# A change to a kernel

A Trainium2 kernel in Tile. Each change is traced through the code before it is run; then its result is given, and at the end why.

## The inputs

From the reference program:

~~~python
D_MODEL = 1024
BATCH = 1
SEQ = 256
DEPTH = 2
CHUNK = 64
EPS = 1e-6
GMLP_BLOCK = 128
A_HEADS = 4
A_WIDTH = D_MODEL // 2
A_HEAD_DIM = A_WIDTH // A_HEADS
POOL_WINDOWS = (2, 4, 8, 16)
B_GROUPS = len(POOL_WINDOWS)
B_WIDTH = D_MODEL // 2
B_GROUP_DIM = B_WIDTH // B_GROUPS
AB_IN_WIDTH = 2 * A_WIDTH + B_WIDTH
AB_OUT_WIDTH = A_WIDTH + B_WIDTH
RWKV_HEAD_DIM = 64
RWKV_HEADS = D_MODEL // RWKV_HEAD_DIM
DECAY_RANK = max(32, round(1.8 * D_MODEL ** 0.5 / 32) * 32)
AAA_RANK = max(32, round(1.8 * D_MODEL ** 0.5 / 32) * 32)
MV_RANK = max(32, round(1.3 * D_MODEL ** 0.5 / 32) * 32)
GATE_RANK = max(32, round(0.6 * D_MODEL ** 0.8 / 32) * 32)
GN_EPS = 64e-5
FFN_HIDDEN = ((8 * D_MODEL // 3 + 255) // 256) * 256
N_EVEN = (DEPTH + 1) // 2
N_ODD = DEPTH // 2
DEPTH_2 = 1
CONV_DIM = 1024
CONV_KERNEL = 31
N_HEADS = 8
QK_NOPE_DIM = 128
QK_ROPE_DIM = 64
V_HEAD_DIM = 128
Q_LORA_RANK = 384
KV_LORA_RANK = 256
ROPE_THETA = 10000.0
Q_BLOCK = 128
N_BRANCHES = 2
def setup_inputs(seed=0):
    out = dict(first_inputs(seed))
    for name, value in second_inputs(seed + 1).items():
        if name != "x":
            out[name + "_2"] = value
    return out
def setup_inputs(seed=0):
    import zlib
    import numpy as np
    out = dict(_drawn_inputs(seed))
    spreads = {}
    factors = {'ffn_norm': 2.889,
     'final_norm': 2.98,
     'sgu_gain': 6.13,
     'rwkv_w1': 8.0,
     'rwkv_w2': 8.0,
     'rwkv_a0': 3.2,
     'rwkv_a1': 3.386,
     'rwkv_a2': 3.439,
     'rwkv_k_k': 3.658,
     'rwkv_ln_w': 3.125,
     'rwkv_ln_b': 6.662,
     'b_ada_2': 3.875,
     'g_pre_mix_2': 7.677,
     'g_post_mix_2': 28.172,
     'g_pre_mlp_2': 24.687,
     'g_post_mlp_2': 30.048,
     'conv_b_2': 64.0,
     'conv_norm_g_2': 44.976,
     'conv_norm_b_2': 200.0,
     'q_norm_g_2': 8.0,
     'kv_norm_g_2': 8.0}
    for name, (base, spread) in spreads.items():
        noise = np.random.default_rng([zlib.crc32(name.encode()), seed]).standard_normal(out[name].shape)
        drawn = base * np.exp(spread * noise) if base else spread * noise
        out[name] = __import__('jax').numpy.asarray(drawn.astype(out[name].dtype))
    for name, factor in factors.items():
        out[name] = (out[name] * factor).astype(out[name].dtype)
    return out
~~~

## The kernel

This version passes the check below. Parts that the changes do not touch are left out, as marked.

~~~python
import math
from contextlib import ExitStack
import numpy as np
import concourse.bass as bass
import concourse.tile as tile
from concourse import mybir
F32 = mybir.dt.float32
F32R = mybir.dt.float32r
BF16 = mybir.dt.bfloat16
I32 = mybir.dt.int32
U32 = mybir.dt.uint32
AF = mybir.ActivationFunctionType
ALU = mybir.AluOpType
AX = mybir.AxisListType
P = 128
T = 256
D = 1024
KD = 8
NF = 22
NM = 32
CHT = 8
# ... lines 22 to 45 left out
    ("conv_w", 248),
]
_o = 0
for _n, _c in _PVL:
    PV[_n] = _o
    _o += _c
# ... lines 52 to 58 stand in the diff
for _n, _c in _CL:
    CST[_n] = _o
    _o += _c
NCST = _o
def consts():
    c = np.zeros((P, NCST), np.float32)
    def put(n, a):
        c[:, CST[n]:CST[n] + a.shape[1]] = a
    p = np.arange(P)
    put("ident", np.eye(P, dtype=np.float32))
    put("ones", np.ones((P, P), np.float32))
    put("bones", (p[:, None] // 64 == p[None, :] // 64).astype(np.float32))
    put("onec", np.full((P, 1), 1.0, np.float32))
# ... lines 72 to 81 stand in the diff
    r = np.ones((P, 256), np.float32)
    r[:, ::64] = 0.0
    put("reset", r)
    pm = np.zeros((P, P), np.float32)
    for m in range(P):
        if m % 64 < 32:
# ... lines 88 to 90 left out
    put("perm", pm)
    put("cmask", np.where(p[:, None] >= p[None, :], 0.0, -1e30).astype(np.float32))
    return c
def pool_counts():
    t = np.arange(16)
    return np.concatenate(
        [np.float32(w) / np.minimum(t + 1, w).astype(np.float32) for w in (2, 4, 8, 16)]
    ).astype(np.float32)[None, :]
def w_block(inputs, src):
    if isinstance(src[0], tuple):
        return np.hstack([w_block(inputs, part)[:, 0:64] for part in src])
    name, layer, r0, nr, rpad, segs = src
    w = inputs[name]
    w = w[layer]
    out = np.zeros((P, P), np.float32)
    o = 0
    for c0, n in segs:
        for q in (rpad if isinstance(rpad, tuple) else (rpad,)) if c0 is not None else ():
# ... lines 109 to 113 left out
class Weights:
# ... lines 115 to 131 left out
    def load_to(self, c):
        while self.nload <= min(c, NCH - 1):
            for _ in self.load():
                pass
    def split(self, parts=1):
# ... lines 137 to 142 left out
        hi = self.hp.tile([P, CHT * P], F32R, tag="hi", name="hi")
        lo = self.hp.tile([P, CHT * P], F32R, tag="lo", name="lo")
# ... lines 145 to 148 left out
        for i in range(parts):
            s = slice(i * n, (i + 1) * n)
            self.nc.scalar.activation(out=hi[:, s], in_=raw[:, s], func=AF.Copy)
            eng.tensor_tensor(out=lo[:, s], in0=raw[:, s], in1=hi[:, s].bitcast(F32), op=ALU.subtract)
            yield
        self.hl[c] = (hi, lo)
        self.nsplit += 1
    def split_to(self, pos):
        last = min(pos, NTILES - 1) // CHT
        while self.nsplit <= last:
            self.load_to(self.nsplit + self.ahead)
            for _ in self.split():
# ... lines 161 to 175 left out
    def take(self, srcs):
# ... lines 177 to 181 left out
        hi, lo = self.hl[q]
# ... lines 183 to 193 left out
        t = self.k.mp.tile([P, 512], F32, tag="sq" if self.parts else "acc", name="sq", bufs=2)
# ... lines 195 to 209 left out
class Kern:
    def __init__(self, ctx, tc, io, stop=None, dbg=None):
# ... lines 212 to 214 left out
        self.cp = self.pool("cst", 1)
        self.rawp = self.pool("raw", 4)
        self.hlp = self.pool("hl", 4)
        self.xp = self.pool("x", 1)
        self.mp = self.pool("mid", 3)
        self.tp = self.pool("tiny", 3)
        self.ps = self.pool("ps", 8, space=bass.MemoryType.PSUM)
        self.sp = None
        self.ws = Weights(self.nc, io["w"], self.rawp, self.hlp)
# ... lines 224 to 228 left out
    def pool(self, name, bufs, ctx=None, **k):
        return (ctx or self.ctx).enter_context(self.tc.tile_pool(name=name, bufs=bufs, **k))
    def phase(self, bufs, mids):
# ... lines 232 to 234 left out
        self.sp = self.pool(f"phase{self.nph}", bufs, ctx, reuse_waits="tile")
        return ctx
    def after(self, n, fn):
        self.later.append([n, fn])
# ... lines 239 to 257 left out
    def slot(self, name, shape=(P, KD, T), dt=F32):
        return self.sp.tile(list(shape), dt, tag="s", name=name)
    def mid(self, name, shape=(P, 512), dt=F32):
        return self.sp.tile(list(shape), dt, tag="m", name=name, bufs=self.nmid)
    def tiny(self, name, shape, dt=F32, tag="t", bufs=None):
        return self.tp.tile(list(shape), dt, tag=tag, name=name, bufs=bufs)
    def bank(self, name="ps", shape=(P, 512), dt=F32):
        return self.ps.tile(list(shape), dt, tag="ps", name=name)
    def pv(self, n, j=0, w=1):
        return self.pvt[:, PV[n] + j:PV[n] + j + w]
    def cst(self, n, w):
        return self.cstt[:, CST[n]:CST[n] + w]
    def tt(self, out, a, b, op):
        self.nc.vector.tensor_tensor(out=out, in0=a, in1=b, op=op)
    def stt(self, out, a, s, b, op0, op1, **k):
        self.nc.vector.scalar_tensor_tensor(out=out, in0=a, scalar=s, in1=b, op0=op0, op1=op1, **k)
    def ts(self, out, a, s1, s2, op0, op1=None):
        if op1 is None:
            self.nc.vector.tensor_scalar(out=out, in0=a, scalar1=s1, scalar2=None, op0=op0)
        else:
            self.nc.vector.tensor_scalar(out=out, in0=a, scalar1=s1, scalar2=s2, op0=op0, op1=op1)
    def act(self, out, a, f, **k):
        self.nc.scalar.activation(out=out, in_=a, func=f, **k)
    def mm(self, out, lhsT, rhs, start=True, stop=True):
# ... lines 282 to 289 stand in the diff
        self.act(self.tiny("wa", [P, 1], tag="n2m"), z[:, 0:1], AF.Copy)
        ps = self.bank("warm")
        for _ in range(10):
            self.mm(ps, z[:, 0:P], z)
    def busy(self, n):
        o = self.cst("ones", 128).bitcast(BF16)
# ... lines 296 to 301 stand in the diff
    def mm3(self, out, w, x, first, last):
        (wh, wl), (xh, xl) = w, x
        self.mm(out, wh, xh, first, False)
        self.mm(out, wh, xl, False, False)
        self.mm(out, wl, xh, False, last)
    def gemm(self, X, ks, banks, epi, kouter=2):
        i = 0
        if kouter:
            grp = banks[:kouter]
            pss = [self.bank() for _ in grp]
            for ki, k in enumerate(ks):
                for b, ps in zip(grp, pss):
                    for j, src in enumerate(b):
                        w = self.ws.take([src(k)])
                        self.mm3(ps[:, j * T:(j + 1) * T], w, X(k), ki == 0 and j == 0, ki == len(ks) - 1)
            for ps in pss:
                epi(i, ps)
                i += 1
        for b in banks[kouter:]:
            ps = self.bank()
            for j, src in enumerate(b):
                for ki, k in enumerate(ks):
                    w = self.ws.take([src(k)])
                    self.mm3(ps[:, j * T:(j + 1) * T], w, X(k), ki == 0 and j == 0, ki == len(ks) - 1)
            epi(i, ps)
            i += 1
    def mm3_tok(self, pss, w, x, first, last, halves=(0, 1)):
        (wh, wl), (xh, xl) = w, x
        for tt in halves:
            s = slice(tt * P, (tt + 1) * P)
            self.mm(pss[tt], xh[:, s], wh, first, False)
            self.mm(pss[tt], xh[:, s], wl, False, False)
            self.mm(pss[tt], xl[:, s], wh, False, last)
    def gemm_tok(self, X, ks, srcs, epi):
        pss = [self.bank() for _ in range(2)]
        for ki, k in enumerate(ks):
            self.mm3_tok(pss, self.ws.take(srcs(k)), X(k), ki == 0, ki == len(ks) - 1)
        for tt in range(2):
            epi(tt, pss[tt])
    def rsqrt(self, m, shape, tag, idle=False, rows=slice(0, P)):
        n = 2
        t = self.tiny("rs_t", shape, tag=tag + "t", bufs=n)[rows]
        y = self.tiny("rs_y", shape, tag=tag + "y", bufs=n + 1)[rows]
        p = self.tp.tile(list(shape[:1]) + [16], F32, tag="rsp", name="rs_p", bufs=4)[rows, 0:shape[1]]
        self.ts(t.bitcast(U32), m.bitcast(U32), 1, None, ALU.logical_shift_right)
        self.ts(y.bitcast(I32), t.bitcast(I32), -1.0, RS_MAGIC, ALU.mult, ALU.add)
        if self.ws.share or idle:
# ... lines 349 to 353 left out
            self.ts(p, t, 0.375, -1.25, ALU.mult, ALU.add)
# ... lines 355 to 369 left out
    def table(self, f, last):
        self.act(self.tiny("wa", [P, 1], tag="n2m"), last, f, scale=0.0)
    def rsqrt_act(self, m, shape, tag):
        s = self.tiny("rs_t", shape, tag=tag + "t", bufs=2)
        y = self.tiny("rs_y", shape, tag=tag + "y", bufs=3)
        self.act(s, m, AF.Sqrt)
        self.nc.vector.reciprocal(out=y, in_=s)
# ... lines 377 to 381 left out
        ps = self.bank("sums")
# ... lines 383 to 388 left out
    def rstd(self, ps, width, eps, idle=False):
# ... lines 390 to 396 left out
        for tt in range(2):
# ... lines 398 to 402 left out
        ps = self.bank("bcps")
# ... lines 404 to 409 left out
    def split(self, hi, lo, x, scale=None):
# ... lines 411 to 413 left out
        self.act(hi, x, AF.Identity, scale=col)
        self.stt(lo, x, col, hi.bitcast(F32), ALU.mult, ALU.subtract)
    def rb(self, bc, n=2):
# ... lines 417 to 439 left out
    def main_x(self, n=T):
        return (self.xp.tile([P, KD, n], F32R, tag="xh", name="xh"),
                self.xp.tile([P, KD, n], F32R, tag="xl", name="xl"))
# ... lines 443 to 448 left out
    def gemm_fold(self, xs, srcs):
        pss = [self.bank("fold") for _ in srcs]
# ... lines 451 to 455 left out
    def ffn(self, layer, xs, sums, nxt):
        xh, xl = xs
# ... lines 458 to 491 left out
    def mixer(self, xs, sums, nxt):
        nc = self.nc
        xh, xl = xs
        X = lambda k: (xh[:, k, :], xl[:, k, :])
# ... lines 496 to 530 left out
        ss = self.tiny("ss", [P, 2], tag="vss")
# ... lines 532 to 535 left out
        psb, psv = [self.bank() for _ in range(2)], [self.bank() for _ in range(2)]
# ... lines 537 to 589 left out
        self.gemm(X, range(KD), [[lambda k, m=m: win(k, m) for m in (2 * j, 2 * j + 1)] for j in range(2)], epi_u, kouter=0)
# ... lines 591 to 601 left out
    def rwkv(self, sums, nxt):
# ... lines 603 to 607 left out
        pair = lambda name: sp.tile([P, 4112], F32, tag="pair", name=name, bufs=2)
# ... lines 609 to 644 left out
        di = lambda ms: eg[ms.start // 4][:, 2048:3072].rearrange("p (a t) -> p a t", a=4)[:, ms.start % 4:ms.start % 4 + 2, :]
        ddg = [e[:, 3072:4112].rearrange("p (m c t) -> p m c t", m=4, c=4) for e in eg]
        dd = lambda ms: ddg[ms.start // 4][:, ms.start % 4:ms.start % 4 + 2]
        two = lambda j: slice(2 * j, 2 * j + 2)
        X2 = self.sp.tile([P, 2, T], F32R, tag="gs", name="X2", bufs=1)
        def low_rank():
            z = self.mid("z", (P, 2, T))
            self.tt(z, psw.rearrange("p (x t) -> p x t", x=2), self.rb(bcs), ALU.mult)
            self.tt(z[:, 0, 1:T], z[:, 0, 1:T], z[:, 1, 0:T - 1], ALU.add)
            up = slice(64, 128)
            self.act(z[up, 1, :], z[0:64, 0, :], AF.Tanh)
            for i in range(2):
                v = z[up, 1 - i, :]
                hi = self.sp.tile([P, T], F32R, tag="tb", name="tb", bufs=2)
                self.act(hi[up, :], v, AF.Copy)
                self.act(X2[0:64, i, :], v, AF.Copy)
                self.tt(X2[up, i, :], v, hi[up, :].bitcast(F32), ALU.subtract)
        def decay_rate(i, j):
# ... lines 663 to 671 left out
            if i == 0:
                o = flat(S(two(j)))
                self.ts(o, o, 1.0, None, ALU.add)
        def run_sums(j):
            for m in range(2):
                o = S(two(j))[:, m, :]
                nc.vector.tensor_tensor_scan(out=o, data0=self.cst("reset", 256), data1=o,
                                             initial=0.0, op0=ALU.mult, op1=ALU.add)
        hb = self.tiny("hb", [P, 3, KD], tag="hb", bufs=1)
        w0h, a0h = hb[:, 0, :], hb[:, 1, :]
        self.ts(hb[:, 0:2, :].rearrange("p a k -> p (a k)"), self.pv("w0", 0, 16), 0.5, None, ALU.mult)
        ka, ika = hb[:, 2, :], self.tiny("ika", [P, KD], tag="ika")
        self.ts(ka, self.pv("k_a", 0, 8), 0.5, None, ALU.mult)
        self.ts(ika, self.pv("k_a", 0, 8), -0.5, 1.0, ALU.mult, ALU.add)
        xr = self.main_x()
        xk = self.slot("xk")
        psr = [self.bank("r") for _ in range(4)]
        ws.share = 0.0
        for k in range(KD):
            hn_tile(k)
            t = self.mid("xm", (P, T))
# ... lines 693 to 710 left out
        BK = [self.slot("BK", (P, 4, 4, 2, 64)) for _ in range(2)]
        AR = [self.slot("AR", (P, 4, 4, 2, 64)) for _ in range(2)]
        rk = self.slot("rk")
        c4 = lambda ap: ap.rearrange("p a (c t) -> p a c t", c=4)
        arv = lambda X, j, x: X[j // 2][:, 2 * j % 4:2 * j % 4 + 2, :, x, :]
        dC = self.tiny("dC", [P, KD, 4], tag="dC")
        def decays(j):
            ms = two(j)
            nc.vector.memset(dd(ms)[:, :, :, 0:1], 1.0)
            self.act(dd(ms)[:, :, :, 1:65], c4(S(ms)), AF.Exp, scale=-0.5 * DEC)
            self.act(flat(di(ms)), flat(S(ms)), AF.Exp, scale=0.5 * DEC)
            self.tt(arv(AR, j, 1), psr[j].rearrange("p (a c t) -> p a c t", a=2, c=4), dd(ms)[:, :, :, 1:65], ALU.mult)
            for m in range(2):
                self.act(rk[:, 2 * j + m, :], half(psr[j], m), AF.Copy, scale=self.pv("r_k", 2 * j + m))
# ... lines 725 to 731 stand in the diff
            for m in range(2):
                self.act(kku[:, m, :], half(ps, m), AF.Copy, scale=self.pv("k_k", 2 * j + m))
            for m in range(2):
                self.act(u[:, m, :], av(ms)[:, m, :], AF.Identity, scale=ka[:, 2 * j + m:2 * j + m + 1],
                         bias=ika[:, 2 * j + m:2 * j + m + 1])
            sq = self.mid("sqk", (P, 2, T))
            self.act(flat(sq), flat(kku), AF.Square)
            self.stt(arv(AR, j, 0), c4(kku), -1.0, dd(ms)[:, :, :, 0:64], ALU.mult, ALU.mult)
            t, kp = self.mid("t", (P, 2, T)), self.mid("kp", (P, 2, T))
            self.stt(t, av(ms), 1.0, kku, ALU.add, ALU.mult)
            self.tt(arv(BK, j, 0), c4(t), c4(di(ms)), ALU.mult)
            self.tt(flat(kp), ps, flat(u), ALU.mult)
            self.tt(arv(BK, j, 1), c4(kp), c4(di(ms)), ALU.mult)
# ... lines 745 to 765 stand in the diff
        def key_half(g, between):
            pss = [self.bank("k") for _ in range(2)]
            for kk in range(4):
                w = ws.take_whole([full("rwkv_w_k", 0, k, m * P) for k in (2 * kk, 2 * kk + 1) for m in range(4 * g, 4 * g + 4)])
                for i, k in enumerate((2 * kk, 2 * kk + 1)):
                    for m in range(4):
                        self.mm(half(pss[m // 2], m), w[4 * i + m], xk[:, k, :], k == 0 and m % 2 == 0, k == KD - 1)
                between(kk)
            psk[2 * g], psk[2 * g + 1] = pss
        def between0(kk):
            decays(kk)
# ... lines 777 to 783 stand in the diff
            for i in range(4):
                for par in range(2):
                    q = slice(64 * par, 64 * par + 64)
# ... lines 787 to 793 stand in the diff
        def by_tokens(g, cs):
            for c in cs:
                ps = self.bank("bkt")
                for i in range(4):
# ... lines 798 to 814 stand in the diff
            ps = self.bank("cf")
# ... lines 816 to 825 stand in the diff
                            cf[:, tt, 8:16].unsqueeze(2).to_broadcast([P, 8, 64]), ALU.mult)
                    continue
# ... lines 828 to 839 stand in the diff
            n, w = 31 - s, s + 1
            t = sp.tile([P, T], F32, tag="tb", name="tb", bufs=2)
            tv = t[:, 0:n * w].rearrange("p (a b) -> p a b", a=n)
            h = [(0, n)] if n * w < 100 else [(0, n // 2), (n // 2, n)]
            for a, b in h:
                self.tt(tv[:, a:b, :], Ab[:, s + 1 + a:s + 1 + b, s:s + 1].to_broadcast([P, b - a, w]),
                        Xb[:, s:s + 1, 0:w].to_broadcast([P, b - a, w]), ALU.mult)
            for a, b in h:
                o = Xb[:, s + 1 + a:s + 1 + b, 0:w]
# ... lines 849 to 862 left out
        psv = [[None, None] for _ in range(2)]
        def values(n):
            for tt in range(2):
                psv[tt][n] = self.bank("v")
            for k in range(KD):
# ... lines 868 to 870 left out
                for tt in range(2):
                    self.mm(psv[tt][n], xv[:, k, tt * P:(tt + 1) * P], wt[:, 512 * (k % 2):512 * (k % 2) + 512], k == 0, k == KD - 1)
# ... lines 873 to 885 left out
        ABX = self.slot("ABX", (P, 2, 32, 32))
        Ab, Xb = ABX[:, 0], ABX[:, 1]
        nc.gpsimd.memset(Xb, 0.0)
        v0, v1, ga = values(0), values(1), gates()
        next(v0)
        for j in (2, 3):
            sqs[j] = keys(j)
        next(v0)
        by_problems(0)
        next(v0)
        scores(0, 1)
# ... lines 897 to 911 stand in the diff
            psg = next(ga)
        gm = self.mid("gm")
        gmt = gm[:, 0:448].rearrange("p (t c) -> p t c", t=2)
        self.act(gmt[:, :, 0:P], psg[:, 0:320].rearrange("p (t c) -> p t c", t=2)[:, :, 0:P], AF.Tanh, scale=0.5)
        for tt in range(2):
            self.act(gmt[:, tt, P:224].rearrange("p (a b) -> p a b", a=3),
                     psg[:, tt * 160 + P:tt * 160 + 160].unsqueeze(1).to_broadcast([P, 3, 32]), AF.Tanh, scale=0.5)
        self.table(AF.Sqrt, gmt[:, 1, 223:224])
        gh = sp.tile([P, 512], F32R, tag="gs", name="gh", bufs=1)
        gl = self.mp.tile([P, T], F32R, tag="bc", name="gl", bufs=2)
        def gate_turn():
            ps = self.bank("gt")
            for tt in range(2):
                self.tr(ps[:, tt * P:(tt + 1) * P], gmt[:, tt, 0:P], P)
                self.tr(ps[0:96, T + tt * P:T + (tt + 1) * P], gmt[:, tt, P:224], P)
            z = self.mid("gz")
            for q, o in ((slice(0, P), slice(0, T)), (slice(0, 96), slice(T, 2 * T))):
                self.ts(z[q, o], ps[q, o], 0.5, 0.5, ALU.mult, ALU.add)
                self.act(gh[q, o], z[q, o], AF.Copy)
            self.tt(gl, z[:, 0:T], gh[:, 0:T].bitcast(F32), ALU.subtract)
            q, o = slice(32, 64), slice(T, 2 * T)
            self.tt(gh[q, o], z[q, o], gh[q, o].bitcast(F32), ALU.subtract)
        for g in range(2):
            for cs in ((0, 1), (2, 3)):
                next(v0)
# ... lines 937 to 1004 stand in the diff
            heads = lambda ap: ap.rearrange("p (a b) -> p a b", b=64)
            va = self.tiny("va", [P, 16], tag="gv", bufs=2)
            for gs in ((0, 1),) if tt == 0 else ((0,), (1,)):
                o = slice(8 * gs[0], 8 * gs[-1] + 8)
                for g in gs:
                    nc.vector.tensor_reduce(out=va[:, 8 * g:8 * g + 8], in_=heads(sq[g]), axis=AX.X, op=ALU.add)
                self.ts(va[:, o], va[:, o], 1.0 / 64, GN_EPS, ALU.mult, ALU.add)
                rs = self.rsqrt_act(va[:, o], [P, 8 * len(gs)], f"g{8 * len(gs)}")
                for g in gs:
                    yv = heads(yn[tt][:, g * 512:(g + 1) * 512])
                    r = rs[:, 8 * (g - gs[0]):8 * (g - gs[0]) + 8]
                    eng[g].tensor_tensor(out=yv, in0=yv, in1=r.unsqueeze(2).to_broadcast([P, 8, 64]), op=ALU.mult)
        def turn(tt, j):
            ts = slice(tt * P, (tt + 1) * P)
            ps = self.bank("yt")
            for i in range(2):
                m = 2 * j + i
                self.tr(ps[:, i * P:(i + 1) * P], yn[tt][:, m * P:(m + 1) * P], P)
            t = self.mid("yt", (P, 2, P)) if tt == 0 else None
            for i in range(2):
                o, iv, g = rk[:, 2 * j + i, ts], ps[:, i * P:(i + 1) * P], self.pv("ln_w", 2 * j + i)
                if tt == 0:
                    self.act(t[:, i, :], iv, AF.Copy, scale=g)
                else:
                    self.stt(o, iv, g, o, ALU.mult, ALU.add)
            if tt == 0:
                o = rk[:, 2 * j:2 * j + 2, ts]
                nc.gpsimd.tensor_tensor(out=o, in0=o, in1=t, op=ALU.add)
        W = self.xp.tile([P, 16, 64], F32, tag="xh", name="W")
# ... lines 1034 to 1040 stand in the diff
                self.mm(ps[rows(par), vcol(i)], AR[g][rows(par), i, c, x, :], old[rows(par), 4 * g + i, :],
# ... lines 1042 to 1051 stand in the diff
                ov, iv = o[0:64, 8 * g + par:8 * g + 8:2, :], ps[rows(par), 0:256].rearrange("p (a b) -> p a b", a=4)
                if par == 0:
                    nc.vector.tensor_copy(out=ov, in_=iv)
                else:
                    self.act(ov, iv, AF.Copy)
        Wn = removals(0)
        for c in range(4):
            uv = UV[c // 2][:, c % 2, :]
            uvh = uv.rearrange("p (a b) -> p a b", a=16)
            old, st = sts[:, (c + 1) % 2], sts[:, c % 2]
            Wp = Wn
            with self.tc.high_priority():
                for g in range(2):
                    if c:
                        by_state(g, c, 0, Wp[g], old, False)
                    copy_out(W, g, Wp[g])
# ... lines 1068 to 1074 stand in the diff
                    for i, par in ips:
                        self.mm(ps[rows(par), vcol(i)], BK[g][:, i, c, par, :], uv[:, vcol(8 * g + 2 * i + par)])
                    gs4 = slice(4 * g, 4 * g + 4)
                    o, iv = st[:, gs4, :], ps[:, 0:256].rearrange("p (a b) -> p a b", a=4)
                    dcb = dC[:, gs4, c:c + 1].to_broadcast([P, 4, 64])
                    if c:
                        self.tt(o, iv, old[:, gs4, :], ALU.add)
# ... lines 1082 to 1087 stand in the diff
            yh = yn[c // 2].rearrange("p (a b) -> p a b", a=16)
            for g in range(2):
                ps = self.bank("Y")
# ... lines 1091 to 1097 stand in the diff
                    sq = [self.mid("gsq") for _ in range(2)]
                for par in range(2):
                    ov = yh[y0:y0 + 64, 8 * g + par:8 * g + 8:2, :]
                    iv = ps[rows(par), 0:256].rearrange("p (a b) -> p a b", a=4)
                    if par == 0:
                        nc.vector.tensor_copy(out=ov, in_=iv)
# ... lines 1104 to 1110 stand in the diff
                for j in range(4):
                    turn(0, j)
        w0 = ws.take([("rwkv_g2", 0, 0, P, 0, ((m * P, P),)) for m in range(KD)])
        w1 = ws.take([("rwkv_g2", 0, P, 32, (0, 32, 64), ((m * P, P),)) for m in range(KD)])
        nc.gpsimd.tensor_copy(out=w1[0][64:96, :], in_=w1[1][64:96, :])
        gf = [self.bank("g2") for _ in range(4)]
        def gated(j):
            turn(1, j)
            for ms in ((slice(0, 1), slice(1, 2)) if j == 0 else (slice(2 * j, 2 * j + 2),)):
                o = flat(rk[:, ms, :])
                self.tt(o, o, gf[j][:, (ms.start - 2 * j) * T:(ms.stop - 2 * j) * T], ALU.mult)
                self.split(flat(yx[0][:, ms, :]), flat(yx[1][:, ms, :]), o)
        for m in range(KD):
            c = slice(m * P, (m + 1) * P)
# ... lines 1125 to 1130 stand in the diff
        nx = nxt()
        ws.share = 0.0
        self.gemm(XX(yx), range(KD), pairs("rwkv_w_o"), self.residual_epi(*nx))
        return nx
    def ada_setup(self):
        nc = self.nc
        self.cb = self.ap.tile([P, D], F32, tag="cb", name="cb", bufs=1)
        nc.sync.dma_start(out=self.cb, in_=self.io["c"].partition_broadcast(P))
        self.act(self.cb, self.cb, AF.Silu)
        if not hasattr(self, "mod"):
            self.mod = self.cp.tile([P, 48], F32, tag="mod", name="mod")
        def step(j):
            t = self.ap.tile([P, D], F32, tag="ada", name="ada", bufs=2)
# ... lines 1144 to 1146 left out
    def ada_done(self):
        self.tt(self.mod, self.mod, self.pv("b_ada", 0, 48), ALU.add)
        m = self.mod
        gs = self.cp.tile([P, 32], F32, tag="gs", name="gs")
# ... lines 1151 to 1157 left out
    def modulate(self, k, xs, scol, bc, shift):
        t = self.mid("mod", (P, T,), F32)
        xh, xl = xs[0][:, k, 0:T], xs[1][:, k, 0:T]
        self.stt(t, self.h[:, k, :], scol, bc, ALU.mult, ALU.mult)
        self.act(xh, t, AF.Identity, bias=shift[:, k:k + 1])
        self.stt(xl, t, shift[:, k:k + 1], xh.bitcast(F32), ALU.add, ALU.subtract)
    def rope_tables(self):
        nc = self.nc
        pi = self.cst("reset", T).bitcast(I32)
        ang = self.mid("ang", (P, T,), F32)
        nc.vector.tensor_copy(out=ang, in_=pi)
        self.ts(ang, ang, self.cst("invf", 1), None, ALU.mult)
        rope = self.slot("rope", (P, 2, T))
# ... lines 1171 to 1173 left out
        for j, ph in ((0, 0.25), (1, 0.0)):
            k = self.mid("k", (P, T,), F32)
            r = rope[:, j, :]
            self.ts(k, ang, 1.0 / (2.0 * math.pi), ph, ALU.mult, ALU.add)
            self.ts(k, k, MAGIC, MAGIC, ALU.add, ALU.subtract)
# ... lines 1179 to 1182 left out
            if j == 0:
                self.ts(r, r, math.pi / 2, None, ALU.add)
            self.ts(r, r, 3.141592, -3.141592, ALU.min, ALU.max)
# ... lines 1186 to 1188 left out
    def mixer2(self, xs, sums, nxt):
# ... lines 1190 to 1195 left out
        cmask = self.slot("cmask", (P, 2, P), BF16)
        nc.vector.tensor_copy(out=cmask[:, 0, :], in_=self.cst("cmask", 128))
        nc.vector.tensor_copy(out=cmask[:, 1, :], in_=self.cst("ident", 128))
        lat = {}
        def stats():
            ps1, ps2 = sums[0].done(), sums[1].done()
            m = self.tiny("m14", [P, 4], tag="n4m")
            self.ts(m[:, 2:4], ps1[:, 0:2], 1.0 / D, EPS, ALU.mult, ALU.add)
            self.ts(m[:, 0:2], ps2[:, 0:2], 1.0 / D, None, ALU.mult)
# ... lines 1205 to 1216 left out
        X = lambda k: (xs[0][:, k, 0:T], xs[1][:, k, 0:T])
        NFOLD = 3
        pss = self.gemm_fold(xs, [lambda k, m=m, j=j: win(k, j * 1024 + m * P) for m in range(NFOLD) for j in range(2)])
# ... lines 1220 to 1264 left out
        for i, ps in enumerate(pss):
# ... lines 1266 to 1275 left out
        self.gemm(X, range(KD), [[lambda k, c=c: win(k, c) for c in (2048, 2176)],
                                 [lambda k, c=c: win(k, c) for c in (2304, 2432)],
                                 [lambda k: win(k, 2560), kr_src]], epi_lat, kouter=2)
# ... lines 1279 to 1303 left out
        self.gemm(X, range(KD), [[lambda k, m=m: win(k, m * P), lambda k, m=m: win(k, 1024 + m * P)] for m in range(NFOLD, 8)],
                  epi_glu, kouter=0)
# ... lines 1306 to 1308 left out
        def copied(dst, scale=1.0):
            return lambda j, ps: self.act(dst[:, 2 * j:2 * j + 2, :], v2(ps), AF.Copy, scale=scale)
# ... lines 1311 to 1422 left out
        ch, cl = self.new_x("c")
# ... lines 1424 to 1439 left out
        def ln4():
            rb = self.bcast(ln["r"])
            for j in range(4):
                ms = slice(2 * j, 2 * j + 2)
# ... lines 1444 to 1459 left out
        def epi_m(j, ps):
            t = self.mid("ya", (P, 2, T,), F32)
            ms = slice(2 * j, 2 * j + 2)
# ... lines 1463 to 1469 left out
    def post(self, X, ks, banks, gcol, xs, xcol, sums):
        pss = {}
# ... lines 1472 to 1498 left out
    def mlp(self, xs, sums):
# ... lines 1500 to 1503 left out
        src = lambda m: (lambda k: full("w_mlp_in_2", 0, k, m * P))
# ... lines 1505 to 1510 left out
        NFOLD = 6
        pss = self.gemm_fold(xs, [src(m) for m in range(NFOLD)])
# ... lines 1513 to 1517 left out
        for m, ps in enumerate(pss):
# ... lines 1519 to 1537 left out
        for tt in range(2):
# ... lines 1539 to 1543 left out
        ss = self.tiny("fs", [P, 2, 3], tag="fs")
# ... lines 1545 to 1566 left out
        pss = [self.bank() for _ in range(3)]
# ... lines 1568 to 1594 left out
        self.cstt = self.cp.tile([P, NCST], F32, tag="cst", name="cstt")
# ... lines 1596 to 1600 left out
        for _ in self.ws.load(2):
# ... lines 1602 to 1689 left out
def layout(inputs, order):
    i = {k: np.asarray(v) for k, v in inputs.items()}
    pv = np.zeros((P, NPV), np.float32)
    def put(n, v):
        c = _cols(v)
        pv[:, PV[n]:PV[n] + c.shape[1]] = c
# ... lines 1696 to 1714 left out
    for n, src in enumerate(order):
# ... lines 1716 to 1749 left out
~~~

## The check

Each version is built for the chip and then run in the instruction-level simulator with its race detector on. The run must end, and the outputs must be finite and agree with the reference within bounds. A version can fail by a data race, a semaphore race, a deadlock, NaN or inf, wrong values, a read of memory that it has not written, or a refusal by the build. The simulator fills memory that was never written with NaN and refuses most reads of bytes that still belong to an earlier tile. Tile gives a tile its slot at its first write; tiles of one tag take their slots in the order in which the code first writes them, while other ready work may be reordered; a deadlock over slots is found when the kernel is built.

## Change 1, to the kernel above

~~~diff
--- before.py
+++ after.py
@@ -52,7 +52,7 @@
 NPV = _o
 CST = {}
 _CL = [
-    ("ident", 128), ("ones", 128), ("onec", 1), ("bones", 128), ("invf", 1), ("hind", 128),
+    ("ident", 128), ("ones", 128), ("onec", 1), ("bones", 128), ("invf", 1), ("hwin", 64),
     ("tri", 128), ("reset", 256), ("perm", 128), ("cmask", 128),
 ]
 _o = 0
@@ -72,10 +72,9 @@
     ex = (np.arange(0, 64, 2, dtype=np.float32) / np.float32(64)).astype(np.float32)
     invf = (np.float32(1.0) / np.power(np.float32(10000.0), ex).astype(np.float32)).astype(np.float32)
     put("invf", invf[p % 32][:, None])
-    hi = np.zeros((P, 8, 16), np.float32)
-    for m in range(8):
-        hi[p, m, 2 * m + p // 64] = 1.0
-    put("hind", hi.reshape(P, 128))
+    hi = np.zeros((P, 64), np.float32)
+    hi[p, 32 + p // 64] = 1.0
+    put("hwin", hi)
     s = (p % 64)[:, None]
     t = (p % 64)[None, :]
     put("tri", np.where(p[None, :] < 64, s < t, s <= t).astype(np.float32))
@@ -282,8 +281,6 @@
         self.nc.tensor.matmul(out=out, lhsT=lhsT, rhs=rhs, start=start, stop=stop, skip_group_check=True)
     def tr(self, out, a, n, p0=0):
         self.nc.tensor.transpose(out, a, self.cst("ident", 128)[p0:p0 + n, p0:p0 + n])
-    def turn(self, out, a, rows):
-        self.mm(out, a, self.cst("ident", 128)[rows, rows])
     def warm(self):
         z = self.mp.tile([P, T], F32, tag="dg", name="warm", bufs=1).bitcast(BF16)
         self.nc.gpsimd.memset(z, 0.0)
@@ -296,6 +293,10 @@
         ps = self.bank("busy")
         for _ in range(n):
             self.mm(ps[:, 0:T], o[:, 0:P], o)
+    def busy_on(self, n, src):
+        ps = self.bank("busy")
+        for _ in range(n):
+            self.mm(ps[:, 0:P], self.cst("ones", 128), src)
     def dump(self, name, ap):
         if name in self.dbg:
             self.nc.sync.dma_start(out=self.dbg[name], in_=ap)
@@ -725,7 +726,7 @@
             nc.vector.tensor_copy(out=dC[:, ms, :], in_=dd(ms)[:, :, :, 64])
         psk = {}
         kps = {}
-        ssps = []
+        pdps = []
         def keys(j):
             ms, ps = two(j), psk[j]
             u, kku = self.mid("u", (P, 2, T)), self.mid("kku", (P, 2, T))
@@ -745,21 +746,17 @@
             kps[j] = kp
             return sq
         def squares(j, sq):
-            if not ssps:
-                ssps.append(self.bank("ssps"))
+            if not pdps:
+                pdps.append(self.bank("pd"))
             for m in range(2):
                 mm = 2 * j + m
-                self.mm(ssps[0][0:16, 0:T], self.cst("hind", 128)[:, mm * 16:(mm + 1) * 16], sq[:, m, :], mm == 0, mm == 7)
+                for b in range(2):
+                    q = 64 * (mm // 4) + 32 * b
+                    for c in range(4):
+                        o = 8 * c + 2 * (mm % 4)
+                        self.mm(pdps[0][q:q + 32, 0:32], self.cst("hwin", 64)[:, 32 - o:64 - o],
+                                sq[:, m, 64 * c + 32 * b:64 * c + 32 * b + 32], mm % 4 == 0 and c == 0, mm % 4 == 3 and c == 3)
         pd = self.tiny("pd", [P, 32], tag="pd")
-        def norms():
-            ss = self.mid("ss16", (16, T))
-            self.ts(ss, ssps[0][0:16, 0:T], 1e-24, 2.0, ALU.max, ALU.mult)
-            for b in range(2):
-                for g in range(2):
-                    for c in range(4):
-                        p0 = 64 * g + 32 * b + 8 * c
-                        nc.sync.dma_start(out=pd[p0:p0 + 8, :],
-                                          in_=ss[8 * g:8 * g + 8, c * 64 + b * 32:c * 64 + b * 32 + 32])
         def rkk(j):
             o = flat(rk[:, two(j), :])
             self.tt(o, o, flat(kps.pop(j)), ALU.mult)
@@ -777,7 +774,7 @@
             for k in (2 * kk, 2 * kk + 1):
                 mix(3, k, xv[:, k, :])
         xv, xg = [self.xp.tile([P, KD, T], F32, tag=t, name=n) for t, n in (("xh", "xv"), ("xl", "xg"))]
-        SC = [pair("SC")[:, 0:4096].rearrange("p (i x t) -> p i x t", i=32, x=2) for _ in range(2)]
+        SC = [pair("SC")[:, 0:4096].rearrange("p (x t i) -> p x t i", i=32, x=2) for _ in range(2)]
         tri = self.cst("tri", 128)
         def scores(c, g):
             pss = [self.bank("sce"), self.bank("sco")]
@@ -787,7 +784,7 @@
                     self.mm(pss[par][:, i * P:(i + 1) * P], BK[g][q, i, c, :, :].rearrange("p a t -> p (a t)"),
                             AR[g][q, i, c, :, :].rearrange("p a t -> p (a t)"))
             for par in range(2):
-                o = SC[g][:, 8 * c + par:8 * c + 8:2, :, :].rearrange("p a x t -> p a (x t)")
+                o = SC[g][:, :, :, 8 * c + par:8 * c + 8:2].rearrange("p x t a -> p a (x t)")
                 iv = pss[par].rearrange("p (a t) -> p a t", a=4)
                 msk = tri.unsqueeze(1).to_broadcast([P, 4, P])
                 self.tt(o, iv, msk, ALU.mult)
@@ -798,17 +795,21 @@
                     self.tr(ps[:, i * P:(i + 1) * P], BK[g][:, i, c, :, :].rearrange("p a t -> p (a t)"), P)
                 self.act(BK[g][:, :, c, :, :], ps.rearrange("p (i a t) -> p i a t", i=4, a=2), AF.Copy)
         def by_problems(g):
-            for e in range(2):
-                ps = self.bank("rb")
-                for i in range(16):
-                    for b in range(2):
-                        q = slice(32 * b, 32 * b + 32)
-                        self.turn(ps[q, i * 32:(i + 1) * 32], SC[g][q, :, 0, 32 * b + 16 * e + i], q)
-                o = Ab[64 * g:64 * g + 64, 16 * e:16 * e + 16, :].rearrange("p a b -> p (a b)")
-                if e == 0 and g == 1:
-                    nc.vector.tensor_copy(out=o, in_=ps[0:64, :])
-                else:
-                    self.act(o, ps[0:64, :], AF.Copy)
+            ps = self.bank("rb")
+            for b in range(2):
+                for e in range(8):
+                    o = 32 * b + 4 * e
+                    self.mm(ps[:, b * T + 32 * e:b * T + 32 * e + 32],
+                            SC[g][:, 0, o:o + 4, :].rearrange("p t h -> p (t h)"), self.cst("ident", 128)[:, 32 * b:32 * b + 32])
+            for q in range(4):
+                for b in range(2):
+                    p0 = 64 * g + 32 * b
+                    o = Ab[p0:p0 + 32, q:32:4, :]
+                    iv = ps[32 * q:32 * q + 32, b * T:b * T + T].rearrange("p (a s) -> p a s", a=8)
+                    if g == 1 and q % 2:
+                        nc.vector.tensor_copy(out=o, in_=iv)
+                    else:
+                        self.act(o, iv, AF.Copy)
         ip = self.tiny("ip", [P, 32], tag="pd")
         cf = self.tiny("cf", [P, 2, 16], tag="cf", bufs=3)
         def coefs():
@@ -816,10 +817,11 @@
             for tt in range(2):
                 for m in range(KD):
                     self.mm(ps[:, 16 * tt + 2 * m:16 * tt + 2 * m + 2], rk[:, m, tt * P:(tt + 1) * P],
-                            self.cst("hind", 128)[:, 0:2])
+                            self.cst("hwin", 64)[:, 32:34])
             self.act(cf.rearrange("p a b -> p (a b)"), ps[:, 0:32], AF.Copy)
+        bos = {}
         def bonus(n):
-            bo = self.hlp.tile([P, 2, 512], F32, tag=("hi", "lo")[n], name="bo")
+            bo = bos[n] = self.hlp.tile([P, 2, 512], F32, tag=("hi", "lo")[n], name="bo")
             for tt in range(2):
                 if n:
                     self.tt(bo[:, tt, :].rearrange("p (a b) -> p a b", a=8), psv[tt][n].rearrange("p (a b) -> p a b", a=8),
@@ -828,12 +830,13 @@
                 for hh in range(8):
                     q = slice(64 * hh, 64 * hh + 64)
                     self.act(bo[:, tt, q], psv[tt][n][:, q], AF.Copy, scale=cf[:, tt, hh:hh + 1])
+        def bonus_turn(n):
             for j in (2 * n, 2 * n + 1):
                 ps = self.bank("bon")
                 for m in (2 * j, 2 * j + 1):
                     for tt in range(2):
                         o = (m % 2) * T + tt * P
-                        self.tr(ps[:, o:o + P], bo[:, tt, (m % 4) * P:(m % 4 + 1) * P], P)
+                        self.tr(ps[:, o:o + P], bos[n][:, tt, (m % 4) * P:(m % 4 + 1) * P], P)
                 for m in (2 * j, 2 * j + 1):
                     self.act(rk[:, m, :], half(ps, m), AF.Identity, bias=self.pv("ln_b", m))
         def solve(s):
@@ -897,15 +900,19 @@
         for j in (2, 3):
             squares(j, sqs[j])
         scores(1, 1)
-        norms()
+        self.ts(pd, pdps[0][:, 0:32], 1e-24, 2.0, ALU.max, ALU.mult)
+        nc.vector.reciprocal(out=ip, in_=pd)
+        nc.vector.tensor_copy(out=Xb.rearrange("p a b -> p (a b)")[:, 0:1024:33], in_=ip)
         scores(2, 1)
         scores(3, 1)
         for j in (2, 3):
             rkk(j)
-        nc.vector.reciprocal(out=ip, in_=pd)
-        nc.vector.tensor_copy(out=Xb.rearrange("p a b -> p (a b)")[:, 0:1024:33], in_=ip)
+        def divided(g):
+            q = slice(64 * g, 64 * g + 64)
+            self.tt(Ab[q], Ab[q], ip[q].unsqueeze(2).to_broadcast([64, 32, 32]), ALU.mult)
+        divided(0)
         by_problems(1)
-        self.tt(Ab, Ab, ip.unsqueeze(2).to_broadcast([P, 32, 32]), ALU.mult)
+        divided(1)
         for s in range(31):
             solve(s)
         for _ in range(4):
@@ -937,68 +944,93 @@
                 by_tokens(g, cs)
         next(v0)
         coefs()
-        for i in range(8):
-            next(v1)
-            if i == 3:
-                bonus(0)
         self.dump("Xb", ABX)
         UV = [self.slot("UV", (P, 2, 1024)) for _ in range(2)]
         for u in UV:
             nc.gpsimd.memset(u[0:64, :, :], 0.0)
-        def copied(o, iv, g):
-            if g == 0:
+        ms, mv = self.tiny("ms", [P, 2, 16], tag="cf", bufs=3), self.tiny("mv", [P, 4, 16], tag="mv", bufs=1)
+        def means(n):
+            for tt in range(2):
+                nc.vector.tensor_reduce(out=ms[:, tt, 8 * n:8 * n + 8], in_=psv[tt][n].rearrange("p (a b) -> p a b", a=8),
+                                        axis=AX.X, op=ALU.add)
+        def upper(n):
+            for c in range(4):
+                o, iv = UV[c // 2][64:128, c % 2, n * 512:(n + 1) * 512], psv[c // 2][n][64 * (c % 2):64 * (c % 2) + 64, :]
+                self.act(o, iv, AF.Copy)
+        def copied(o, iv, e):
+            if e % 2 == 0:
                 nc.vector.tensor_copy(out=o, in_=iv)
             else:
                 self.act(o, iv, AF.Copy)
-        X1 = self.xp.tile([64, 2, 32, 32], F32, tag="xl", name="X1")
-        for e in range(4):
+        X1 = self.xp.tile([P, 2, 32, 32], F32, tag="xl", name="X1")
+        nc.gpsimd.memset(X1, 0.0)
+        block = lambda b: self.cst("ident", 128).rearrange("p (g b h) -> p b g h", g=2, b=2)[:, b]
+        by_col = lambda ps, q: ps[32 * q:32 * q + 32, :].rearrange("p (e a) -> p a e", e=8)
+        def first_block():
+            ps = self.bank("x1")
+            for e in range(8):
+                for q in range(4):
+                    self.mm(ps[32 * q:32 * q + 32, 64 * e:64 * e + 64], Xb[:, :, 4 * e + q], block(0))
+            for q in range(4):
+                copied(X1[0:32, :, :, q:32:4].rearrange("p g h e -> p (g h) e"), by_col(ps, q), q)
+        def blocks(b):
             ps = self.bank("xt")
-            for i in range(8):
+            for e in range(8):
+                self.mm(ps[:, 64 * e:64 * e + 64], Xb[:, 4 * e:4 * e + 4, :].rearrange("p t s -> p (t s)"), block(b))
+            return ps
+        def blocks_out(b, ps):
+            for q in range(4):
                 for g in range(2):
-                    self.turn(ps[32 * g:32 * g + 32, i * 64:(i + 1) * 64], Xb[64 * g:64 * g + 64, 8 * e + i, :], slice(64 * g, 64 * g + 64))
-            for b in range(2):
-                for g in range(2):
-                    copied(SC[g][32 * b:32 * b + 32, :, 0, 32 * b + 8 * e:32 * b + 8 * e + 8],
-                           ps[32 * g:32 * g + 32, :].rearrange("p (i b c) -> p b c i", i=8, b=2)[:, b], g)
-            if e % 2 == 0:
-                ps1 = self.bank("x1")
-            for i in range(8):
-                for g in range(2):
-                    o = (8 * (e % 2) + i) * 32
-                    self.turn(ps1[32 * g:32 * g + 32, o:o + 32], Xb[64 * g:64 * g + 32, :, 8 * e + i], slice(64 * g, 64 * g + 32))
-            if e % 2:
-                for g in range(2):
-                    copied(X1[0:32, g, :, 8 * e - 8:8 * e + 8], ps1[32 * g:32 * g + 32, :].rearrange("p (i c) -> p c i", i=16), g)
-        for e in range(2):
+                    copied(SC[g][32 * b:32 * b + 32, 0, 32 * b + q:32 * b + 32:4, :],
+                           ps[32 * q:32 * q + 32, :].rearrange("p (e g h) -> p g e h", e=8, g=2)[:, g], g)
+        Q = {}
+        rows = lambda par: slice(64 * par, 64 * par + 64)
+        def below(cp):
+            ps = self.bank("q")
+            for i in range(16):
+                for par in range(2):
+                    g, ch = i // 8, 16 * cp + 2 * (i % 8) + par
+                    self.mm(ps[64 * par + 32:64 * par + 64, 32 * i:32 * i + 32], SC[g][:, 0, 32:64, ch], X1[:, g, ch, :])
+            for par in range(2):
+                copied(Q[0][32:64, :, 16 * cp + par:16 * cp + 16:2, :],
+                       ps[64 * par + 32:64 * par + 64, :].rearrange("p (g a t) -> p g a t", g=2, a=8), par)
+        def corner(cp):
+            ps = self.bank("x21")
+            for i in range(16):
+                for par in range(2):
+                    g, ch = i // 8, 16 * cp + 2 * (i % 8) + par
+                    self.mm(ps[64 * par:64 * par + 32, 32 * i:32 * i + 32], Q[0][:, g, ch, :], SC[g][:, 0, 32:64, ch])
             for g in range(2):
-                ps = self.bank("q")
-                for i in range(16):
-                    ch = 16 * e + i
-                    self.mm(ps[32:64, i * 32:(i + 1) * 32], SC[g][0:32, ch, 0, 32:64], X1[0:32, g, ch, :])
-                copied(X1[32:64, g, 16 * e:16 * e + 16, :].rearrange("p a b -> p (a b)"), ps[32:64, :], g)
-        ms, mv = self.tiny("ms", [P, 2, 16], tag="cf", bufs=3), self.tiny("mv", [P, 4, 16], tag="mv", bufs=1)
-        for tt in range(2):
-            for n in range(2):
-                nc.vector.tensor_reduce(out=ms[:, tt, 8 * n:8 * n + 8], in_=psv[tt][n].rearrange("p (a b) -> p a b", a=8),
-                                        axis=AX.X, op=ALU.add)
+                for par in range(2):
+                    copied(SC[g][0:32, 0, 32:64, 16 * cp + par:16 * cp + 16:2].rearrange("p t a -> p a t"),
+                           ps[64 * par:64 * par + 32, T * g:T * g + T].rearrange("p (a t) -> p a t", a=8), par)
+        for i in range(4):
+            next(v1)
+            if i == 1:
+                bonus(0)
+                upper(0)
+                means(0)
+        first_block()
+        xt = [blocks(b) for b in (1, 0)]
+        Q[0] = self.slot("Q", (P, 2, 32, 32))
+        nc.gpsimd.memset(Q[0], 0.0)
+        blocks_out(1, xt[0])
+        next(v1)
+        next(v1)
+        below(0)
+        next(v1)
+        below(1)
+        next(v1)
+        blocks_out(0, xt[1])
+        corner(0)
+        means(1)
         for c in range(4):
             self.act(mv[64:128, c, :], ms[64 * (c % 2):64 * (c % 2) + 64, c // 2, :], AF.Copy, scale=-1.0 / 64)
-        for c in range(4):
-            for n in range(2):
-                o, iv = UV[c // 2][64:128, c % 2, n * 512:(n + 1) * 512], psv[c // 2][n][64 * (c % 2):64 * (c % 2) + 64, :]
-                self.act(o, iv, AF.Copy)
-        for e in range(2):
-            for g in range(2):
-                ps = self.bank("x21")
-                for i in range(16):
-                    ch = 16 * e + i
-                    self.mm(ps[0:32, i * 32:(i + 1) * 32], X1[32:64, g, ch, :], SC[g][32:64, ch, 0, 32:64])
-                copied(SC[g][0:32, 16 * e:16 * e + 16, 0, 32:64], ps[0:32, :].rearrange("p (a b) -> p a b", a=16), g)
+        upper(1)
         for c in range(4):
             o = UV[c // 2][64:128, c % 2, :].rearrange("p (a b) -> p a b", a=16)
             nc.gpsimd.tensor_tensor(out=o, in0=o, in1=mv[64:128, c, :].unsqueeze(2).to_broadcast([64, 16, 64]), op=ALU.add)
         bonus(1)
-        gate_turn()
         yn = [self.hlp.tile([P, 1024], F32, tag=t, name="yn") for t in ("hi", "lo")]
         yx = self.new_x("yx")
         def gn(tt, sq, eng):
@@ -1034,7 +1066,6 @@
         sts = self.xp.tile([P, 2, KD, 64], F32, tag="xl", name="st")
         nc.gpsimd.memset(W[64:128, :, :], 0.0)
         vcol = lambda hh: slice(hh * 64, (hh + 1) * 64)
-        rows = lambda par: slice(64 * par, 64 * par + 64)
         ips = [(i, par) for i in range(4) for par in range(2)]
         def by_state(g, c, x, ps, old, first):
             for i, par in ips:
@@ -1042,10 +1073,11 @@
                         first and i == 0, False)
         def removals(c):
             pss = [self.bank("W") for _ in range(2)]
+            q = slice(64, P) if c == 0 else slice(0, P)
             for g in range(2):
                 for i, par in ips:
-                    self.mm(pss[g][rows(par), vcol(i)], SC[g][:, 8 * c + 2 * i + par, 0, :],
-                            UV[c // 2][:, c % 2, vcol(8 * g + 2 * i + par)], i == 0, c == 0)
+                    self.mm(pss[g][rows(par), vcol(i)], SC[g][q, 0, :, 8 * c + 2 * i + par],
+                            UV[c // 2][q, c % 2, vcol(8 * g + 2 * i + par)], i == 0, c == 0)
             return pss
         def copy_out(o, g, ps):
             for par in range(2):
@@ -1068,7 +1100,7 @@
                 for g in range(2):
                     ps = self.bank("U")
                     for i, par in ips:
-                        self.mm(ps[rows(par), vcol(i)], SC[g][:, 8 * c + 2 * i + par, 0, :], W[:, 8 * g + 2 * i + par, :])
+                        self.mm(ps[rows(par), vcol(i)], SC[g][:, 0, :, 8 * c + 2 * i + par], W[:, 8 * g + 2 * i + par, :])
                     copy_out(uvh, g, ps)
                 for g in range(2) if c < 3 else ():
                     ps = self.bank("S")
@@ -1082,6 +1114,8 @@
                         self.tt(o, o, dcb, ALU.mult)
                     else:
                         self.tt(o, iv, dcb, ALU.mult)
+            if c == 0:
+                corner(1)
             if c < 3:
                 Wn = removals(c + 1)
             y0 = 64 * (c % 2)
@@ -1091,7 +1125,7 @@
                 if c:
                     by_state(g, c, 1, ps, old, True)
                 for i, par in ips:
-                    self.mm(ps[rows(par), vcol(i)], SC[g][:, 8 * c + 2 * i + par, 1, :], uv[:, vcol(8 * g + 2 * i + par)],
+                    self.mm(ps[rows(par), vcol(i)], SC[g][:, 1, :, 8 * c + 2 * i + par], uv[:, vcol(8 * g + 2 * i + par)],
                             c == 0 and i == 0, True)
                 o = yn[c // 2][y0:y0 + 64, g * 512:(g + 1) * 512]
                 if c % 2 == 0 and g == 0:
@@ -1104,7 +1138,11 @@
                     else:
                         self.act(ov, iv, AF.Copy)
                 self.act(sq[g][y0:y0 + 64], o, AF.Square)
+            if c == 0:
+                bonus_turn(0)
+                bonus_turn(1)
             if c == 1:
+                gate_turn()
                 gn(0, sq, (nc.gpsimd, nc.gpsimd))
             elif c == 3:
                 gn(1, sq, (nc.vector, nc.gpsimd))
@@ -1125,6 +1163,7 @@
             self.mm3(half(gf[m // 2], m), (w0[0][:, c], w0[1][:, c]), (gh[:, 0:T], gl), m % 2 == 0, False)
             self.mm(half(gf[m // 2], m), w1[0][0:96, c], gh[0:96, T:2 * T], False, True)
             if m == 6:
+                self.busy_on(8, sq[1][:, 0:P])
                 gated(0)
         for j in range(1, 4):
             gated(j)
~~~

### Trace

1. Hunks in order.
   - Constants: "hind" (128 columns) becomes "hwin" (64).
   - Method `turn` goes and `busy_on` arrives (one "ps" bank, never read).
   - `squares` accumulates straight into bank "pd" and `norms` with its DMAs goes.
   - SC is relaid from (i x t) to (x t i).
   - `by_problems` uses one bank with 128-wide stationaries.
   - `coefs` reads hwin 32:34.
   - `bonus` is split into `bonus` and `bonus_turn`.
   - The reciprocal moves up and the Ab scaling is halved.
   - X1 grows to 128 rows (tag "xl"). A new slot Q (tag "s") appears, with `first_block`, `blocks`, `below` and `corner`.
   - `removals(0)` contracts over rows 64:128. `corner(1)`, `bonus_turn` and `gate_turn` move into the chunk loop. `busy_on` comes at m == 6.

2. Does the sliding window place sums where the DMAs did? `hi[p, 32 + p // 64] = 1.0`, window `32 - o:64 - o`, so the one stands in column o + p//64. First trip mm=0, c=0: o=0, window 32:64. Last trip mm=7, c=3: o=30, window 2:34, within 64 columns. Output row 64*(mm//4)+32b+8c+2(mm%4)+par. The old DMA sent ss row 8g+2(mm%4)+par to 64g+32b+8c+that offset. These agree, and the columns 64c+32b..+32 agree too.

3. Do the interleaved groups in "pd" clear one another? Start is `mm % 4 == 0 and c == 0`, once per q in {0,32,64,96}. Each q is one quadrant. The Trainium skill's PSUM page says a first matmul clears the bank only on the quadrants it writes, and that groups in different quadrants are independent. Within a quadrant every matmul writes all 32 rows and 32 columns, adding zeros elsewhere. Pairs 0,1 fill rows 0:64 and pairs 2,3 rows 64:128, so all rows are written before `self.ts(pd, pdps[0][:, 0:32], ...)`, which follows `squares(j, sqs[j])` for j = 3. Output start 96 is a column tile the TensorE page lists.

4. SC relayout. 4096 = 2*64*32. The write `SC[g][:, :, :, 8c+par:8c+8:2]` rearranged to "p a (x t)" merges x (step 2048) with t (step 32, count 64), which is legal; shape [128,4,128] equals iv. Printed readers are all reindexed: removals, U, Y, by_problems, below, corner; so are the block copies.

5. by_problems: out row 32q+h, column 256b+32e+s, holds SC[32b+s, 0, 32b+4e+q, h]. The copy goes to Ab[64g+32b+h, 4e+q, s], the old placement. Middle trip b=1, e=3: o=44, t'=q gives t=44+q, local 12+q, equal to 4*3+q. K is now 128, so rows 64:128 meet identity zeros. Are they finite? `scores` writes all P partitions through `tri`, and all channels were already needed. That is settled.

6. Scaling: `ip` is computed before `divided(0)`; Ab half 0 comes from `by_problems(0)`, half 1 from `by_problems(1)` before `divided(1)`. The two SBUF inputs start at the same partition in each call. The Xb diagonal is set after the memset and before `solve(0)`.

7. first_block: row 32q+t, column 64e+32g+h holds Xb[64g+h, t, 4e+q]. `by_col` gives [32, (g h), e], and the destination X1[0:32, :, :, q:32:4] has g step 1024 and h step 32, mergeable. This is the old X1. The moving operand `block(0)` is [128,2,32] against a two-dimensional 64-column output. Is that taken? The element count is 64 either way and the access pattern has room; the Trainium skill does not say more about the builder's shape test. It stays a small doubt.

8. blocks: row 32q+s, column (e g h) holds Xb[64g+32b+h, 4e+q, s]; it goes to SC[32b+s, 0, 32b+4e+q, h], as before. Block 1 is out before `below`, block 0 before `corner(0)`.

9. below/corner. i=0, par=0, cp=0: channel 0. i=15, par=1, cp=1: g=1, channel 16+14+1=31. `below` contracts SC rows 0:128 with X1, whose rows 32:128 are zero from `nc.gpsimd.memset(X1, 0.0)`; rows 0:32 were filled by first_block. Its result goes to Q[32:64], all 32 channels after cp 0 and 1. `corner` multiplies Q (zero outside 32:64) with SC[:, 0, 32:64, ch], whose rows 32:64 hold the block-1 inverse. It writes rows 0:32 only after `below` read them. The product equals the old `X1[32:64]` one. No row unwritten in SC, X1 or Q is read.

10. Is `corner(1)` too late? Chunk c uses channels 8c..8c+7; c=0,1 need 0..15, done by corner(0). Channels 16..31 are first needed by `removals(2)` at c == 1, after corner(1) at c == 0. In `removals(0)`, dropping rows 0:64 drops only products with the zeroed `u[0:64]`.

11. values(1): `next(v1)` runs 4+1+1+1+1 = 8 times, as before. `means(1)` and `upper(1)` follow the eighth. `means(0)` and `upper(0)` need only v0, ended before `coefs()`; `bonus(0)` also needs the `cf` that `coefs()` writes.

12. Slots. Q's memset follows the last readers of Xb (`blocks`), so ABX's slot can serve it; Q's last read is corner(1), before yx is written in `gated`. X1 is 8 KiB, as xg was under "xl"; `sts` is first written after `below(1)`. Banks around `blocks`: two v1, x1, two xt, then q: six or so of eight, each with a reader printed just behind. At c == 0: two Wn plus short-lived ones.

13. Held tiles. bo0 and bo1 live until c == 0 with yn in the same tags: two of four slots each, and the rwkv_g2 takes follow the loop. Splits ahead are left out of the print. gm now lives to c == 1 beside two gsq and gz: four "m" tiles, while keys(3) already holds sq2, kp2, u, kku, sq3 and t together, six. `gl` and `gh` are written before the gate matmuls.

14. bonus_turn overwrites rk after `coefs` read it and before `turn(0, j)` adds to it at c == 1. That order is kept by the code.

15. busy_on reads sq[1], filled on both halves at c = 2 and 3; its bank beside four gf and a yt fits eight. Other users of "hind" or `self.turn` in unprinted lines cannot be checked, though none are printed.

16. Weighing: no fault was found. The riskiest new accesses are the full-height contractions over X1 and Q, closed by `nc.gpsimd.memset(X1, 0.0)` and `nc.gpsimd.memset(Q[0], 0.0)`. Remaining doubts are a builder refusal of the three-dimensional moving operand, and slot pressure in unseen lines. The forecast is a pass.

Verdict before the run: it passes the check (chance of passing: 78 in 100).

### Result

The version passed the check. It also gave the right result on a Trainium2 chip.

## Why change 1 passed

A near version produced NaN or inf:

~~~text
NonfiniteError: gsq_5035 has 59 nan elements, 0.1800537109375%
~~~

From that version to this one:

~~~diff
--- before.py
+++ after.py
@@ -289,9 +289,13 @@
         for _ in range(10):
             self.mm(ps, z[:, 0:P], z)
-    def busy(self, n, src=None):
-        o = (self.cst("ones", 128) if src is None else src[:, 0:P]).bitcast(BF16)
+    def busy(self, n):
+        o = self.cst("ones", 128).bitcast(BF16)
         ps = self.bank("busy")
         for _ in range(n):
             self.mm(ps[:, 0:T], o[:, 0:P], o)
+    def busy_on(self, n, src):
+        ps = self.bank("busy")
+        for _ in range(n):
+            self.mm(ps[:, 0:P], self.cst("ones", 128), src)
     def dump(self, name, ap):
         if name in self.dbg:
@@ -1160,5 +1164,5 @@
             self.mm(half(gf[m // 2], m), w1[0][0:96, c], gh[0:96, T:2 * T], False, True)
             if m == 6:
-                self.busy(10, sq[1])
+                self.busy_on(8, sq[1][:, 0:P])
                 gated(0)
         for j in range(1, 4):
~~~

The easiest place to break is the filler matmul at `m == 6`, whose bank nobody reads. The deciding rule comes from the message and the code: the simulator's finiteness check covers what a matmul reads, even when its result is discarded.

The near version called `self.busy(10, sq[1])`, which took `src[:, 0:P]` and applied `.bitcast(BF16)`. That makes 128 fp32 columns into 256 bf16 columns. Half of those are the low 16 bits of an fp32 square, an arbitrary pattern that can spell a bf16 NaN. The count fits: 128 × 256 = 32768 elements, and 59 / 32768 is 0.1800537109375%, exactly the message's figure for `gsq_5035`. So the squares need not be NaN; the view makes them so.

The passing version keeps the type: `busy_on` passes `self.cst("ones", 128)` and `sq[1][:, 0:P]` as fp32, after `self.act(sq[g][y0:y0 + 64], o, AF.Square)` has filled both halves at c = 2 and c = 3. The surviving `busy` still bitcasts, but only `ones`, where 1.0 splits into bf16 1.0 and 0.

The widened contractions over X1 and Q hold because `nc.gpsimd.memset(X1, 0.0)` and `nc.gpsimd.memset(Q[0], 0.0)` zero the extra rows.

The trace in hindsight. The forecast was right. Steps 2 to 11 carried it: the recounted window, layouts, channel ranges and eight `next(v1)` calls hold. Step 14 names the wrong chunk: by its indentation the `turn(0, j)` loop follows `gn(1, ...)` under `elif c == 3:`, so it adds to `rk` at c == 3, not at c == 1; the order it claims, after `bonus_turn` at c == 0, still holds. Step 15 was incomplete: it checked who fills `sq[1]` and the bank count, but not the type in which the matmul reads it, which is what separates this version from the near one. The pass settles the doubt about the moving operand `block(0)` and the slot pressure left open in steps 7 and 16. Steps 12, 13 and 15 rested partly on left-out lines: other holders of banks and "m" tiles, the splits ahead, and other users of `hind` or `self.turn`.

To carry over. When a filler matmul is pointed at live fp32 data, check the dtype of its operands: a bf16 bitcast turns low fp32 halves into values that can be NaN, and this simulator stops on them although the product is never read.
